# Regrouped input loads with row-ordered transposes, and a new split of the output evictions between the Vector and Scalar engines

A Trainium2 kernel in Tile, reviewed for correctness before it was run.

## The reference

~~~python
import numpy as np
def setup_inputs():
    n_experts, capacity, hidden, expert_hidden = 8, 256, 512, 2048
    return {
        "x": np.random.randn(n_experts, capacity, hidden).astype(np.float32),
        "w1": np.random.randn(n_experts, hidden, expert_hidden).astype(np.float32),
        "w2": np.random.randn(n_experts, expert_hidden, hidden).astype(np.float32),
        "b1": np.random.randn(n_experts, expert_hidden).astype(np.float32),
        "b2": np.random.randn(n_experts, hidden).astype(np.float32),
    }
def reference(x: np.ndarray, w1: np.ndarray, w2: np.ndarray,
              b1: np.ndarray, b2: np.ndarray) -> np.ndarray:
    h = np.matmul(x, w1) + b1[:, np.newaxis, :]
    h = np.maximum(h, 0)
    return (np.matmul(h, w2) + b2[:, np.newaxis, :]).astype(np.float32)
import numpy as _np_drawn
_drawn = setup_inputs
def setup_inputs():
    _np_drawn.random.seed(5911908)
    return _drawn()
~~~

## The kernel before

This version passed the check below.

~~~python
from contextlib import ExitStack
import concourse.bass as bass
import concourse.tile as tile
from concourse import bass_utils, mybir
from concourse._compat import with_exitstack
@with_exitstack
def kernel_body(
    ctx: ExitStack,
    tc: tile.TileContext,
    x: bass.AP,
    w1: bass.AP,
    w2: bass.AP,
    b1: bass.AP,
    b2: bass.AP,
    out: bass.AP,
):
    nc = tc.nc
    fp32 = mybir.dt.float32
    fp16 = mybir.dt.float16
    relu = mybir.ActivationFunctionType.Relu
    PE = mybir.EngineType.PE
    E, T, H = x.shape
    M = w1.shape[2]
    P = 128
    nTB = T // P
    nKC = H // P
    nJ = M // P
    half = nJ // 2
    FIRST = 12
    B = 32
    nB = P // B
    LAG = 3
    NW = 3
    NPH = 4
    GROUPS = {0: 4, 4: 2}
    HALVED = (E - 2, E - 1)
    X_LOADS = {2: 2, 4: 4}
    group_of = {first + i: (first, n) for first, n in GROUPS.items() for i in range(n)}
    def sbuf(name, shape, dtype):
        return ctx.enter_context(nc.sbuf_tensor(name, shape, dtype))
    def sem(name):
        return ctx.enter_context(nc.semaphore(name=name))
    ones1 = sbuf("ones1", [1, P], fp16)
    warm = sbuf("warm", [1, P], fp16)
    b2_sb = sbuf("b2_sb", [1, (LAG + E) * H], fp16)
    b1_rows = sbuf("b1_rows", [E * nB, M // nB], fp32)
    b1T = sbuf("b1T", [P, nJ * B + nB - 1], fp32)
    w1_sb = sbuf("w1_sb", [P, NW * nKC * M], fp16)
    w2_sb = sbuf("w2_sb", [P, NW * nJ * H], fp16)
    xT = sbuf("xT", [P, 2 * nKC * T], fp16)
    hT = sbuf("hT", [P, (LAG + 1) * nJ * T], fp16)
    x32 = [sbuf(f"x32_{e}", [P, nTB, H], fp32) for e in range(2)]
    x16 = {}
    for e in range(2):
        x16[e] = (sbuf(f"x_{e}", [P, nTB, H], fp16), 0, nTB)
    x_group = {}
    for first, n in X_LOADS.items():
        R = n * T // P
        x_group[first] = sbuf(f"x_{first}", [P, R, H], fp16)
        for i in range(n):
            x16[first + i] = (x_group[first], i * (P // n), R)
    results = {}
    for first, n in GROUPS.items():
        t = sbuf(f"out_{first}", [P, n * nTB, H], fp32)
        for i in range(n):
            results[first + i] = t
    results[E - 2], results[E - 1] = x32
    ph = ctx.enter_context(nc.psum_tensor("ph", [P, NPH, H], fp32))
    po = ctx.enter_context(nc.psum_tensor("po", [P, 2 * nTB * H], fp32))
    landed = {}
    def load(engine, key, **kw):
        landed[key] = sem(f"d_{key}")
        engine.dma_start(**kw).then_inc(landed[key], 16)
    s_b1 = sem("b1T")
    s_xT = sem("xT")
    s_ph = sem("ph")
    s_credit = sem("ph_free")
    s_po = sem("po")
    s_out = [sem(f"out{tb}") for tb in range(nTB)]
    s_go = sem("weights")
    s_last = sem("last_stores")
    nc.vector.sem_inc(s_last, 16 * len(HALVED))
    def transposes(e):
        t, p0, R = x16[e]
        n = R // nTB
        if e >= 2:
            first = max(f for f in X_LOADS if f <= e)
            nc.vector.wait_ge(landed[f"x{first}"], 16)
            nc.vector.wait_ge(s_ph, nJ * (e - 1))
        mine = xT[:, e % 2 * nKC * T : (e % 2 + 1) * nKC * T].rearrange("p (kc t) -> p kc t", kc=nKC)
        last = None
        for g in range(T // R // B):
            src = t[p0 + B * g : p0 + B * (g + 1)]
            for b in range(nB):
                block = src[:, :, b * (H // nB) : (b + 1) * (H // nB)].rearrange(
                    "p (n tb) (i kc) -> p tb kc n i", tb=nTB, kc=nKC)
                dst = mine[b * B : (b + 1) * B].rearrange(
                    "p kc (tb g i n) -> p tb g kc n i", tb=nTB, i=B, n=n)
                if n == 1:
                    last = nc.vector.transpose(out=dst[:, :, g, :, 0, :], in_=block[:, :, :, 0, :])
                    continue
                for tb in range(nTB):
                    last = nc.vector.transpose(out=dst[:, tb, g], in_=block[:, tb])
        return last
    nc.vector.memset(ones1[:], 1.0)
    tc.keep_in_program_order(nc.scalar.activation(out=warm[:], in_=ones1[:], func=relu))
    tc.keep_in_program_order(nc.scalar.dma_start(
        out=b1_rows[:], in_=b1.rearrange("e (b i) -> (e b) i", b=nB)))
    for e in range(2):
        nc.sync.dma_start(out=x32[e][:], in_=x[e].rearrange("(p tb) h -> p tb h", tb=nTB))
    nc.vector.tensor_copy(out=x16[0][0][:], in_=x32[0][:])
    transposes(0)
    tc.keep_in_program_order(nc.scalar.copy(out=x16[1][0][:], in_=x32[1][:]))
    section = ctx.enter_context(ExitStack())
    by_hand = section.enter_context(tc.tile_critical(
        sync_engine=mybir.EngineType.SP, no_gpsimd_drain=True))
    def load_x(first):
        n = X_LOADS[first]
        R = n * T // P
        load(nc.gpsimd, f"x{first}", out=x_group[first][:],
             in_=x[first : first + n].rearrange("e (p r) h -> (e p) r h", r=R))
    def load_w1(e):
        if e >= NW:
            nc.gpsimd.wait_ge(s_ph, nJ * (e - NW + 1))
        at = e % NW * nKC * M
        load(nc.gpsimd, f"w1_{e}",
             out=w1_sb[:, at : at + nKC * M].rearrange("p (kc m) -> p kc m", kc=nKC),
             in_=w1[e].rearrange("(p kc) m -> p kc m", kc=nKC))
    def load_w2(e):
        if e >= NW:
            nc.gpsimd.wait_ge(s_po, nTB * (e - NW + 1))
        dst = w2_sb[:, e % NW * nJ * H : (e % NW + 1) * nJ * H].rearrange("p (j h) -> p j h", j=nJ)
        src = w2[e].rearrange("(p j) h -> p j h", j=nJ)
        cuts = (0, FIRST, nJ) if e in HALVED else (0, nJ)
        for lo, hi in zip(cuts, cuts[1:]):
            load(nc.gpsimd, f"w2_{e}_{lo}", out=dst[:, lo:hi], in_=src[:, lo:hi])
    def flush(first):
        n = GROUPS[first]
        for tb in range(nTB):
            nc.gpsimd.wait_ge(s_out[tb], first + n)
        load(nc.gpsimd, f"out{first}", in_=results[first][:],
             out=out[first : first + n].rearrange("e (p r) h -> (e p) r h", r=n * nTB))
    load_w1(0)
    load(nc.gpsimd, "b2", out=b2_sb[:, LAG * H :],
         in_=b2.rearrange("e h -> (e h)").rearrange("(o f) -> o f", o=1))
    for s in range(1, E + LAG - 1):
        if s < E:
            if s in X_LOADS:
                load_x(s)
            load_w1(s)
        if s >= LAG:
            load_w2(s - LAG)
    load_w2(E - 1)
    tc.wait_critical_data_deps()
    for first in GROUPS:
        flush(first)
    nc.vector.sem_inc(s_last, -16 * len(HALVED))
    nc.vector.sem_inc(s_xT, 1)
    for b in range(nB):
        turned = nc.vector.transpose(
            out=b1T[b * B : (b + 1) * B, nB - 1 - b : nB - 1 - b + nJ * B],
            in_=b1_rows[:].rearrange("r (i j) -> r j i", j=nJ),
        )
    turned.then_inc(s_b1, 1)
    def evict(e, tb):
        engine = nc.vector if tb else nc.scalar
        copy = nc.vector.tensor_copy if tb else nc.scalar.copy
        first, n = group_of.get(e, (e, 1))
        rows = P // n
        at = (e - first) * rows
        engine.wait_ge(s_po, nTB * e + tb + 1)
        for k in range(n):
            bank = (e % 2 * nTB + tb) * H
            last = copy(out=results[e][at : at + rows, k * nTB + tb, :],
                        in_=po[k * rows : (k + 1) * rows, bank : bank + H])
        last.then_inc(s_out[tb], 1)
    for s in range(E + LAG):
        if s + 1 < E:
            transposes(s + 1).then_inc(s_xT, 1)
        if s >= LAG:
            evict(s - LAG, 1)
    nc.scalar.wait_ge(s_b1, 1)
    for s in range(E + LAG):
        if s < E:
            split = group_of.get(s, (s, 1))[1]
            if s > LAG:
                nc.scalar.wait_ge(s_po, nTB * (s - LAG))
            for j in range(nJ):
                mine = hT[:, s % (LAG + 1) * nJ * T : (s % (LAG + 1) + 1) * nJ * T]
                bias_at = j * B + s * nB + nB - 1
                nc.scalar.wait_ge(s_ph, nJ * s + j + 1)
                nc.scalar.activation(
                    out=mine.rearrange("p (tb j k i) -> p j tb k i", tb=nTB, j=nJ, k=split)[:, j],
                    in_=ph[:, j % NPH, 0:T].rearrange("p (tb i k) -> p tb k i", tb=nTB, k=split),
                    func=relu,
                    bias=b1T[:, bias_at : bias_at + 1],
                    scale=1.0,
                ).then_inc(s_credit, 1)
        if s >= LAG:
            evict(s - LAG, 0)
    for first in GROUPS:
        nc.scalar.wait_ge(landed[f"out{first}"], 16)
    def go(key, n=1):
        nc.sync.wait_ge(landed[key], 16)
        nc.sync.sem_inc(s_go, n)
    def store(e, p0, p1, engine):
        dst = out[e].rearrange("(p r) h -> p r h", r=nTB)
        engine.dma_start(out=dst[p0:p1], in_=results[e][p0:p1]).then_inc(s_last, 16)
    for s in range(E + LAG):
        if s == 0:
            nc.sync.wait_ge(landed["b2"], 16)
        if s < E:
            nc.sync.wait_ge(s_xT, s + 1)
            go(f"w1_{s}")
        e = s - LAG
        if e >= 2:
            for tb in range(nTB):
                nc.sync.wait_ge(s_out[tb], e - 1)
        if e >= 0 and e not in HALVED:
            go(f"w2_{e}_0", 2 * nTB)
        elif e == E - 2:
            go(f"w2_{e}_0")
            go(f"w2_{e}_{FIRST}", 2 * nTB - 1)
        elif e == E - 1:
            go(f"w2_{e}_0")
            for tb in range(nTB):
                nc.sync.wait_ge(s_out[tb], e)
            store(E - 2, 0, P, nc.sync)
            go(f"w2_{e}_{FIRST}", 2 * nTB - 1)
    for tb in range(nTB):
        nc.sync.wait_ge(s_out[tb], E)
    store(E - 1, 0, P, nc.sync)
    nc.tensor.sem_inc(s_credit, NPH)
    def take(s, n=1):
        nc.tensor.wait_ge(s, n).then_inc(s, -n)
    def at(value, most):
        return nc.tensor.snap(value.with_bounds(min_val=0, max_val=most))
    with nc.Fori(0, E + LAG, 1, engines=[PE]) as s:
        nc.tensor.wait_ge(s_credit, NPH)
        w_at = at(s % NW * (nKC * M), (NW - 1) * nKC * M)
        with nc.tensor.If(s < E):
            x_at = at(s % 2 * (nKC * T), nKC * T)
            take(s_go)
            with nc.Fori(w_at, w_at + nJ, half, engines=[PE]) as w_from:
                w_from = w_from.with_bounds(min_val=0, max_val=(NW - 1) * nKC * M + half)
                for j in range(half):
                    for kc in range(nKC):
                        last = nc.tensor.matmul(
                            ph[:, j % NPH, 0:T],
                            w1_sb[:, bass.ds(w_from + (kc * M + j), P, nJ)],
                            xT[:, bass.ds(x_at + kc * T, T)],
                            start=(kc == 0),
                            stop=(kc == nKC - 1),
                        )
                        if kc == 0:
                            last.wait_op(s_credit, j + 1, "sem-ge")
                    last.then_inc(s_ph, 1)
                nc.tensor.sem_inc(s_credit, -half)
        with nc.tensor.If(s >= LAG):
            t_at = at((s + 1) % (LAG + 1) * (nTB * H), LAG * nTB * H)
            with nc.Fori(t_at, t_at + nTB * H, H, engines=[PE]) as t:
                t = t.with_bounds(min_val=0, max_val=((LAG + 1) * nTB - 1) * H)
                nc.tensor.wait_ge(s_go, 1)
                bank = po[:, bass.ds((t % (2 * nTB * H)).with_bounds(min_val=0, max_val=(2 * nTB - 1) * H), H)]
                nc.tensor.matmul(bank, ones1[:], b2_sb[:, bass.ds(s * H, H)],
                                 start=True, stop=False)
                for j in range(nJ):
                    if j == FIRST:
                        nc.tensor.wait_ge(s_go, 2)
                    last = nc.tensor.matmul(
                        bank,
                        hT[:, bass.ds(t * (nJ * P // H) + j * P, P)],
                        w2_sb[:, bass.ds(w_at + j * H, H)],
                        start=False,
                        stop=(j == nJ - 1),
                    )
                last.then_inc(s_po, 1)
                nc.tensor.sem_inc(s_go, -2)
    section.close()
    landing = nc.sync.nop().wait_op(s_last, 16 * len(HALVED), "sem-ge")
    tc.add_manual_dep(landing.ins, by_hand.name, mybir.DependencyInfo(
        mybir.DependencyClass.NoSync, mybir.DependencyReason.DATA), reason="behind the section")
_INS = ['x', 'w1', 'w2', 'b1', 'b2']
_OUTS = [((8, 256, 512), 'float32')]
def kernel(**inputs):
    import numpy as _np
    import concourse.bacc as _bacc
    import concourse.tile as _tile
    from concourse import mybir as _mybir
    from concourse.bass_utils import run_bass_kernel_spmd as _run
    nc = _bacc.Bacc("TRN2", target_bir_lowering=False, num_devices=1)
    arrays, args = {}, []
    for name in _INS:
        a = _np.ascontiguousarray(inputs[name])
        if a.dtype.kind in "iu":
            a = a.astype(_np.int64)
        arrays[f"in_{name}_dram"] = a
        args.append(nc.dram_tensor(f"in_{name}_dram", a.shape, _mybir.dt.from_np(a.dtype), kind="ExternalInput").ap())
    for i, (shape, dtype) in enumerate(_OUTS):
        dt = _mybir.dt.from_np(_np.dtype(dtype))
        args.append(nc.dram_tensor(f"out_{i}_dram", shape, dt, kind="ExternalOutput").ap())
    with _tile.TileContext(nc) as tc:
        kernel_body(tc, *args)
    r = _run(nc, [arrays], core_ids=[0])
    got = tuple(r.results[0][f"out_{i}_dram"] for i in range(len(_OUTS)))
    return got[0]
~~~

## The change

The change loads experts 2–5 in one DMA and 6–7 in another. Where the load and store groupings allow, each 32-row block is transposed for all its rows in one Vector instruction, and the ScalarE activation's access pattern restores the order that the store needs. Once the first-layer work is finished, ScalarE has nothing else to do, so it also takes the second token block's evictions for the last three experts. The Vector loop therefore ends at `range(E)`.

~~~diff
--- before.py
+++ after.py
@@ -33,9 +33,9 @@
     NW = 3
     NPH = 4
     GROUPS = {0: 4, 4: 2}
     HALVED = (E - 2, E - 1)
-    X_LOADS = {2: 2, 4: 4}
+    X_LOADS = {2: 4, 6: 2}
     group_of = {first + i: (first, n) for first, n in GROUPS.items() for i in range(n)}
     def sbuf(name, shape, dtype):
         return ctx.enter_context(nc.sbuf_tensor(name, shape, dtype))
     def sem(name):
@@ -79,8 +79,20 @@
     s_out = [sem(f"out{tb}") for tb in range(nTB)]
     s_go = sem("weights")
     s_last = sem("last_stores")
     nc.vector.sem_inc(s_last, 16 * len(HALVED))
+    def rows_of(e):
+        return x16[e][2] // nTB, group_of.get(e, (e, 1))[1]
+    def by_row(e):
+        n, m = rows_of(e)
+        return n == 1 or m == 1 or n == m
+    def columns(e, ap):
+        n, m = rows_of(e)
+        if by_row(e) and n == m:
+            return ap.rearrange("p (k tb i) -> p tb k i", tb=nTB, k=m)
+        if by_row(e) and n > 1:
+            return ap.rearrange("p (n tb i) -> p tb i n", tb=nTB, n=n)
+        return ap.rearrange("p (tb i k) -> p tb k i", tb=nTB, k=m)
     def transposes(e):
         t, p0, R = x16[e]
         n = R // nTB
         if e >= 2:
@@ -91,17 +103,19 @@
         last = None
         for g in range(T // R // B):
             src = t[p0 + B * g : p0 + B * (g + 1)]
             for b in range(nB):
-                block = src[:, :, b * (H // nB) : (b + 1) * (H // nB)].rearrange(
-                    "p (n tb) (i kc) -> p tb kc n i", tb=nTB, kc=nKC)
-                dst = mine[b * B : (b + 1) * B].rearrange(
-                    "p kc (tb g i n) -> p tb g kc n i", tb=nTB, i=B, n=n)
-                if n == 1:
-                    last = nc.vector.transpose(out=dst[:, :, g, :, 0, :], in_=block[:, :, :, 0, :])
+                block = src[:, :, b * (H // nB) : (b + 1) * (H // nB)]
+                dst = mine[b * B : (b + 1) * B]
+                if by_row(e):
+                    last = nc.vector.transpose(
+                        out=dst.rearrange("p kc (r g i) -> p g kc r i", r=R, i=B)[:, g],
+                        in_=block.rearrange("p r (i kc) -> p kc r i", kc=nKC))
                     continue
                 for tb in range(nTB):
-                    last = nc.vector.transpose(out=dst[:, tb, g], in_=block[:, tb])
+                    last = nc.vector.transpose(
+                        out=dst.rearrange("p kc (tb g i n) -> p tb g kc n i", tb=nTB, i=B, n=n)[:, tb, g],
+                        in_=block.rearrange("p (n tb) (i kc) -> p tb kc n i", tb=nTB, kc=nKC)[:, tb])
         return last
     nc.vector.memset(ones1[:], 1.0)
     tc.keep_in_program_order(nc.scalar.activation(out=warm[:], in_=ones1[:], func=relu))
     tc.keep_in_program_order(nc.scalar.dma_start(
@@ -162,10 +176,11 @@
             in_=b1_rows[:].rearrange("r (i j) -> r j i", j=nJ),
         )
     turned.then_inc(s_b1, 1)
     def evict(e, tb):
-        engine = nc.vector if tb else nc.scalar
-        copy = nc.vector.tensor_copy if tb else nc.scalar.copy
+        by_vector = tb == 1 and e < E - LAG
+        engine = nc.vector if by_vector else nc.scalar
+        copy = nc.vector.tensor_copy if by_vector else nc.scalar.copy
         first, n = group_of.get(e, (e, 1))
         rows = P // n
         at = (e - first) * rows
         engine.wait_ge(s_po, nTB * e + tb + 1)
@@ -173,32 +188,34 @@
             bank = (e % 2 * nTB + tb) * H
             last = copy(out=results[e][at : at + rows, k * nTB + tb, :],
                         in_=po[k * rows : (k + 1) * rows, bank : bank + H])
         last.then_inc(s_out[tb], 1)
-    for s in range(E + LAG):
+    for s in range(E):
         if s + 1 < E:
             transposes(s + 1).then_inc(s_xT, 1)
         if s >= LAG:
             evict(s - LAG, 1)
     nc.scalar.wait_ge(s_b1, 1)
     for s in range(E + LAG):
         if s < E:
-            split = group_of.get(s, (s, 1))[1]
             if s > LAG:
                 nc.scalar.wait_ge(s_po, nTB * (s - LAG))
             for j in range(nJ):
                 mine = hT[:, s % (LAG + 1) * nJ * T : (s % (LAG + 1) + 1) * nJ * T]
                 bias_at = j * B + s * nB + nB - 1
                 nc.scalar.wait_ge(s_ph, nJ * s + j + 1)
+                view = columns(s, ph[:, j % NPH, 0:T])
                 nc.scalar.activation(
-                    out=mine.rearrange("p (tb j k i) -> p j tb k i", tb=nTB, j=nJ, k=split)[:, j],
-                    in_=ph[:, j % NPH, 0:T].rearrange("p (tb i k) -> p tb k i", tb=nTB, k=split),
+                    out=mine.rearrange("p (tb j k i) -> p j tb k i", tb=nTB, j=nJ, k=view.shape[2])[:, j],
+                    in_=view,
                     func=relu,
                     bias=b1T[:, bias_at : bias_at + 1],
                     scale=1.0,
                 ).then_inc(s_credit, 1)
         if s >= LAG:
             evict(s - LAG, 0)
+        if s >= E:
+            evict(s - LAG, 1)
     for first in GROUPS:
         nc.scalar.wait_ge(landed[f"out{first}"], 16)
     def go(key, n=1):
         nc.sync.wait_ge(landed[key], 16)
~~~

## The check

The check is the build for the chip, then a run in the instruction-level simulator with its race detector on. The run must end, and the outputs must be finite and agree with the reference within bounds. The ways it can end:

A. it passes
B. a data race: two accesses to the same memory (SBUF, PSUM or DRAM) that nothing orders, a PSUM bank conflict among them
C. a semaphore race: a wait that different increments can meet, or an increment or clear that is not ordered with a wait and can change what the wait sees
D. deadlock or hang: instructions wait on each other for ever, whether the build finds the cycle, the simulator stops, or the run times out
E. NaN or inf turns up in an output or on the way
F. wrong values: finite, but they differ from the reference by more than the check allows
G. a read of memory that was never written or still holds another tile's data, or an access out of bounds
H. the build refuses the kernel: no space, an operand or instruction that the hardware rules do not allow, or a check of the builder such as low-precision accumulation
I. the chip stops the program with an error

## The review, before the run

**Token order.** A by-row transpose puts the token `pl*R + r` in column `r*(T/R) + pl`.
- Experts 0 and 1 (n=1, m=4): column `tb*128 + pl`. The fallback view with k=4 gives token 8i+2k+tb, which is what the store's `r=n*nTB` wants.
- Experts 2 and 3 (n=m=4): column `(2k+tb)*32 + i`, matched by `"p (k tb i) -> p tb k i"`. Correct.
- Experts 4 and 5 (n=4, m=2): the old per-`tb` path, giving 4i+2k+tb. Correct.
- Experts 6 and 7 (n=2, m=1): the view is `[p, 2, 64, 2]` and `view.shape[2]` is 64, so hT gets position `pl*2+n`. Correct.

**Transpose operands.** Input and output are both `[32, kc, r, 32]`, three free dimensions as before. The hidden index is `(b*32+i)*4+kc`, which matches the w1 layout. The trip counts over `g` are 4, 1 and 2, and each covers its expert's partitions.

**Loads.** x tiles of 8 KiB and 4 KiB per partition replace 4 KiB and 8 KiB, so the space is unchanged. `load_x(6)` is queued behind `load_w1(5)`, which needs s_ph ≥ 48, well before `transposes(6)` needs 80. No cycle.

**xT and hT reuse.** `wait_ge(s_ph, nJ * (e - 1))` and `wait_ge(s_po, nTB * (s - LAG))` are unchanged and sufficient.

**Coverage of evictions.** Vector does tb=1 for e=0..4 (s=3..7). Scalar does it for e=5..7 (s=8..10). Each happens once, and s_out[1] still reaches 8. No wait is left short, so no deadlock appears.

**s_out[1], the place that deserves least trust.** Each of the two semaphores used to have one incrementing engine, so a count named a definite set of evictions. Now `last.then_inc(s_out[tb], 1)` for tb=1 comes from Vector five times and then from Scalar three times. The question is whether Vector's e=4 increment is ordered before Scalar's e=5 increment.
- Vector's `evict(4, 1)` waits only for s_po ≥ 10.
- Scalar's `evict(5, 1)` waits for s_po ≥ 12. Scalar never waits on s_out or on anything Vector raises after e=4.
- TensorE runs e=5 after sync's `wait_ge(s_out[tb], e - 1)` with e=5, which is 4. That proves evictions 0..3 only.
- Expert 5 uses po banks 2 and 3 and expert 4 uses banks 0 and 1, so bank reuse does not force the order either.

A late Vector engine can therefore be passed by Scalar. Sync's wait for e=6, `s_out[1] >= 5`, can then be met by Vector 0..3 plus Scalar 5, instead of Vector 0..4. In that order TensorE gets its `go` for expert 6 and overwrites po bank 1 while `evict(4, 1)` has yet to read it. The gpsimd `flush(4)` wait for 6 inherits the ambiguity.

In likely timing Vector copies expert 4 long before TensorE finishes expert 5's 34 matmuls, so values would come out right. Only timing gives that order; no edge does. A detector that asks which increments can satisfy a wait should object to the wait at 5. The wait at 7 is sound by itself, because expert 7 cannot finish before sync's second `go`.

**Other writes by Scalar.** `results[6]` and `results[7]` reuse x32, whose early reads precede the section. Scalar already wrote their tb=0 halves. Partition ranges match the tb=0 evictions. The evictions of e=4 and e=5 write disjoint partitions of `out_4`.

**s_last.** Both stores are still needed for 32, and Vector's −32 precedes its evictions.

**Numerics.** Accumulation and dtypes are unchanged.

A 20%, B 8%, C 64%, D 2%, E 0.5%, F 2%, G 1%, H 2%, I 0.5%.

Forecast: C

## The result

The version failed with a semaphore race.

~~~text
SemaphoreRace: Activation (I-505) increments semaphore 106:out1 from 5 to 6 and is not ordered after SP (I-564)'s wait for it >= 5, which can be met by DVE (I-215) (incremented it to 5) and also by this update: on hardware the wait may pass after either.
~~~

## The repair

A later version passed the same check. Against the failing version:

~~~diff
--- before.py
+++ after.py
@@ -76,6 +76,7 @@
     s_ph = sem("ph")
     s_credit = sem("ph_free")
     s_po = sem("po")
+    s_tail = sem("out_tail")
     s_out = [sem(f"out{tb}") for tb in range(nTB)]
     s_go = sem("weights")
     s_last = sem("last_stores")
@@ -128,6 +129,26 @@
     section = ctx.enter_context(ExitStack())
     by_hand = section.enter_context(tc.tile_critical(
         sync_engine=mybir.EngineType.SP, no_gpsimd_drain=True))
+    def evict(e, tb):
+        by_vector = tb == 1 and e < E - LAG
+        engine = nc.vector if by_vector else nc.scalar
+        copy = nc.vector.tensor_copy if by_vector else nc.scalar.copy
+        first, n = group_of.get(e, (e, 1))
+        rows = P // n
+        at = (e - first) * rows
+        engine.wait_ge(s_po, nTB * e + tb + 1)
+        for k in range(n):
+            bank = (e % 2 * nTB + tb) * H
+            last = copy(out=results[e][at : at + rows, k * nTB + tb, :],
+                        in_=po[k * rows : (k + 1) * rows, bank : bank + H])
+        last.then_inc(s_tail if tb and not by_vector else s_out[tb], 1)
+    def wait_out(engine, n):
+        for tb in range(nTB):
+            if n <= E - LAG:
+                engine.wait_ge(s_out[tb], n)
+        if n > E - LAG:
+            engine.wait_ge(s_out[1], E - LAG)
+            engine.wait_ge(s_tail, n - (E - LAG))
     def load_x(first):
         n = X_LOADS[first]
         R = n * T // P
@@ -150,8 +171,7 @@
             load(nc.gpsimd, f"w2_{e}_{lo}", out=dst[:, lo:hi], in_=src[:, lo:hi])
     def flush(first):
         n = GROUPS[first]
-        for tb in range(nTB):
-            nc.gpsimd.wait_ge(s_out[tb], first + n)
+        wait_out(nc.gpsimd, first + n)
         load(nc.gpsimd, f"out{first}", in_=results[first][:],
              out=out[first : first + n].rearrange("e (p r) h -> (e p) r h", r=n * nTB))
     load_w1(0)
@@ -176,19 +196,6 @@
             in_=b1_rows[:].rearrange("r (i j) -> r j i", j=nJ),
         )
     turned.then_inc(s_b1, 1)
-    def evict(e, tb):
-        by_vector = tb == 1 and e < E - LAG
-        engine = nc.vector if by_vector else nc.scalar
-        copy = nc.vector.tensor_copy if by_vector else nc.scalar.copy
-        first, n = group_of.get(e, (e, 1))
-        rows = P // n
-        at = (e - first) * rows
-        engine.wait_ge(s_po, nTB * e + tb + 1)
-        for k in range(n):
-            bank = (e % 2 * nTB + tb) * H
-            last = copy(out=results[e][at : at + rows, k * nTB + tb, :],
-                        in_=po[k * rows : (k + 1) * rows, bank : bank + H])
-        last.then_inc(s_out[tb], 1)
     for s in range(E):
         if s + 1 < E:
             transposes(s + 1).then_inc(s_xT, 1)
@@ -231,8 +238,7 @@
             go(f"w1_{s}")
         e = s - LAG
         if e >= 2:
-            for tb in range(nTB):
-                nc.sync.wait_ge(s_out[tb], e - 1)
+            wait_out(nc.sync, e - 1)
         if e >= 0 and e not in HALVED:
             go(f"w2_{e}_0", 2 * nTB)
         elif e == E - 2:
@@ -240,12 +246,10 @@
             go(f"w2_{e}_{FIRST}", 2 * nTB - 1)
         elif e == E - 1:
             go(f"w2_{e}_0")
-            for tb in range(nTB):
-                nc.sync.wait_ge(s_out[tb], e)
+            wait_out(nc.sync, e)
             store(E - 2, 0, P, nc.sync)
             go(f"w2_{e}_{FIRST}", 2 * nTB - 1)
-    for tb in range(nTB):
-        nc.sync.wait_ge(s_out[tb], E)
+    wait_out(nc.sync, E)
     store(E - 1, 0, P, nc.sync)
     nc.tensor.sem_inc(s_credit, NPH)
     def take(s, n=1):
~~~

## Which parts matter

Each of these was run through the same check:

- only the part of the repair at lines 79 to 79 (from `s_out = [sem(f"out{tb}") for tb in range(nTB)]`) of the failing version: failed with a semaphore race, as before
- the repair without its part at lines 153 to 154 (from `for tb in range(nTB):`) of the failing version: deadlocked ("DeadlockException: Deadlock detected! / simulate(): machine quiescent with 5 timeline(s) still parked — deadlock: /   core 0 I-1130: parked on SemWait { wait: SyncWait { sync_type: semaphore, id: 132, ant_name: Some("d_out4"), wait_mode: sem_ge_imm, wait_value: Some(16), wait_reg: None }, receive_overhead_ns: 4 }")
- the repair without its part at lines 179 to 191 (from `def evict(e, tb):`) of the failing version: failed with a semaphore race, as before
- the repair without its part at lines 234 to 235 (from `for tb in range(nTB):`) of the failing version: deadlocked ("DeadlockException: Deadlock detected! / simulate(): machine quiescent with 7 timeline(s) still parked — deadlock: /   core 0 I-1221: parked on SemWait { wait: SyncWait { sync_type: semaphore, id: 108, ant_name: Some("weights"), wait_mode: sem_ge_imm, wait_value: Some(1), wait_reg: None }, receive_overhead_ns: 12 }")
- the repair without its part at lines 243 to 248 (from `for tb in range(nTB):`) of the failing version: deadlocked ("DeadlockException: Deadlock detected! / simulate(): machine quiescent with 7 timeline(s) still parked — deadlock: /   core 0 I-1234: parked on SemWait { wait: SyncWait { sync_type: semaphore, id: 108, ant_name: Some("weights"), wait_mode: sem_ge_imm, wait_value: Some(2), wait_reg: None }, receive_overhead_ns: 12 }")

## Why

**The fault.** The change lets two engines raise one counting semaphore. These lines send the second token block to Vector for experts 0 to 4 and to Scalar for experts 5 to 7:

`by_vector = tb == 1 and e < E - LAG`
`last.then_inc(s_out[tb], 1)`

So `out1` gets five increments from Vector, then three from Scalar. Sync still reads it as a count of experts done: `nc.sync.wait_ge(s_out[tb], e - 1)`.

**The message, counted out.** Vector's fifth increment takes `out1` to 5, so DVE I-215 belongs to `evict(4, 1)`. Scalar's first takes it from 5 to 6, so Activation I-505 belongs to `evict(5, 1)`. Sync waits for 5 only once, at e = 6 (s = 9), so that wait is SP I-564.

Nothing orders I-505 after I-564:
- `evict(5, 1)` waits for `po` ≥ 12, that is, expert 5 finished on TensorE.
- TensorE runs expert 5 on the `go` of Sync's trip e = 5. That trip proved only `out1` ≥ 4.
- The wait for 5 comes one trip later.

Vector's `evict(4, 1)` waits for `po` ≥ 10 and has no edge to Scalar. So `out1` may reach 5 as Vector 0–4, or as Vector 0–3 plus Scalar's expert 5. In the second case Sync passes although bank 1 of `po` may still be unread, and expert 6 writes that bank. Before the change all eight increments came from Vector in order, so 5 always meant experts 0–4.

**The repair.** `s_tail` takes Scalar's tail increments: `last.then_inc(s_tail if tb and not by_vector else s_out[tb], 1)`. `out1` then has only Vector's five increments and `out_tail` only Scalar's three. `wait_out` asks `out1` for n up to 5, and for larger n asks for `out1` ≥ 5 and `out_tail` ≥ n − 5. Each value again names a definite set of evictions, so this cures the ambiguity and does not merely silence the check.

For n above 5, `wait_out` drops the wait on `s_out[0]`. That is covered because Scalar issues `evict(s - LAG, 0)` before `evict(s - LAG, 1)`.

**What the runs of parts decide.**
- The new semaphore alone changes nothing: same kind of failure.
- With the old `def evict` left at its later place, that definition rebinds the name before any call. Scalar raises `out1` again, and the semaphore race returns.
- The three wait edits are needed because `out1` now stops at 5.
  - Old `flush(4)`: gpsimd waits for 6, ahead of its `out4` DMA. Scalar's wait on `d_out4`, after its evictions, then never ends.
  - Old wait at e − 1: Sync stops at 6 in trip e = 7, before that trip's `go`. TensorE parks on `weights` ≥ 1.
  - Old waits at e and E: Sync stops at 7, after its first `go` for expert 7 and before its second. TensorE parks on `weights` ≥ 2.

Moving `evict` upward has no effect of its own, since a definition emits nothing. The X_LOADS, `by_row` and `columns` edits stay in the passing version and have nothing to do with the fault.

**Not settled.** The tool names only the wait at 5. The waits for 6 (Sync at e = 7, and `flush(4)`) look open by the same reasoning, but no run reports them. No run shows the output values of the failing version. In the reported run Vector made its increment first.

## On a chip

Yes, in principle: if Vector were late enough, TensorE could write bank 1 of `po` for expert 6 while `evict(4, 1)` still had to read it, and the Trainium skill's PSUM page says that a write overlapping the read raises `PSUM_COLLISION` and that the colliding read returns wrong data; without overlap the old result would be overwritten before it was copied. The code puts expert 5's 34 matmuls between the point that frees Vector and the point that frees Scalar, so harm is unlikely in ordinary timing. This rests on the code, the tool's "on hardware the wait may pass after either" and that page; no chip run is shown.

## The review in hindsight

The review was right, and it named the wait that the tool later reported. The deciding step was to list who increments `s_out[1]` after the change: "for tb=1 comes from Vector five times and then from Scalar three times". It then asked whether an edge orders the two engines, rather than stopping at "s_out[1] still reaches 8", which holds and proves nothing about order.

It closed the possible ordering paths with numbers: `po` ≥ 10 against `po` ≥ 12, Sync's proof of only 4 at e = 5, and the different `po` banks of experts 4 and 5. It also kept likely timing apart from ordering, which is why it chose a semaphore race over wrong values.

Its clearances of the transposes, load grouping and column views agree with the repair, which leaves those lines alone and passes. Its statement that the wait at 7 is sound by itself follows from the code, but no run isolates it. No real flaw stands out.

## What to carry to other kernels

When work moves from one engine to another, list for each semaphore which engines now increment it. A correct total is not enough: an intermediate wait is sound only if no other engine's later increment can stand in for the one it means. Giving each engine its own semaphore restores the meaning of the count, but every wait whose threshold counted the moved increments must then be changed: here, each of the three groups of old waits, left in place, ended in a deadlock.
